# A change to a kernel

A Trainium2 kernel in raw Bass. Each change is traced through the code before it is run; then its result is given, and at the end why.

## The inputs

From the reference program:

~~~python
D_MODEL = 1024
BATCH = 1
SEQ = 256
DEPTH = 2
SC_WIDTH = D_MODEL // 2
SC_KERNEL = 3
MLA_HEADS = 8
MLA_NOPE = 64
MLA_ROPE = 32
MLA_V = 64
MLA_Q_RANK = 384
MLA_KV_RANK = 256
ROPE_BASE = 10000.0
Q_BLOCK = 128
IN_COLS = 3 * SC_WIDTH + MLA_Q_RANK + MLA_KV_RANK + MLA_ROPE
MIX_WIDTH = SC_WIDTH + MLA_HEADS * MLA_V
CONF_KERNEL = 31
CONF_WIDTH = D_MODEL
D_FF = 4 * D_MODEL
N_EVEN = (DEPTH + 1) // 2
N_ODD = DEPTH // 2
EPS = 1e-6
DEPTH_2 = 1
HEAD_DIM = 64
ROPE_THETA = 10000.0
NORM_EPS = 1e-6
NEG_INF = -1e30
DIFF_HEADS = 4
DIFF_V_DIM = 2 * HEAD_DIM
DIFF_WIDTH = DIFF_HEADS * DIFF_V_DIM
NSA_HEADS = 8
NSA_KV_GROUPS = 2
NSA_HEADS_PER_GROUP = NSA_HEADS // NSA_KV_GROUPS
NSA_WIDTH = NSA_HEADS * HEAD_DIM
KV_COLS = NSA_KV_GROUPS * HEAD_DIM
CMP_BLOCK = 32
CMP_STRIDE = 16
CMP_HIDDEN = 4 * HEAD_DIM
SLC_BLOCK = 64
SLC_TOPK = 16
WINDOW = 512
NSA_Q_BLOCK = 64
N_BRANCHES = 3
MIX_WIDTH_2 = DIFF_WIDTH + NSA_WIDTH
_drawn_inputs = setup_inputs
def setup_inputs(seed=0):
    out = dict(first_inputs(seed))
    for name, value in second_inputs(seed + 1).items():
        if name != "x":
            out[name + "_2"] = value
    return out
def setup_inputs(seed=0):
    import zlib
    import numpy as np
    out = dict(_drawn_inputs(seed))
    spreads = {}
    factors = {'even_q_norm': 8.0,
     'even_kv_norm': 7.534,
     'odd_b_pw1': 3.904,
     'odd_ln_b': 4.138,
     'lambda_q1_2': 200.0,
     'lambda_q2_2': 8.0,
     'lambda_k2_2': 8.0,
     'diff_subln_2': 3.244,
     'k_cmp_pos_2': 64.0,
     'v_cmp_pos_2': 4.585,
     'ffn_post_norm_2': 3.014,
     'lambda_k1_2': 8.0,
     'k_cmp_w1_2': 5.223,
     'k_cmp_w2_2': 5.025}
    for name, (base, spread) in spreads.items():
        noise = np.random.default_rng([zlib.crc32(name.encode()), seed]).standard_normal(out[name].shape)
        drawn = base * np.exp(spread * noise) if base else spread * noise
        out[name] = jnp.asarray(drawn.astype(out[name].dtype))
    for name, factor in factors.items():
        out[name] = (out[name] * factor).astype(out[name].dtype)
    return out
~~~

## The kernel

This version passes the check below. Parts that the changes do not touch are left out, as marked.

~~~python
from contextlib import ExitStack
import numpy as np
import concourse.bass as bass
from concourse import mybir
F32 = mybir.dt.float32
F32R = mybir.dt.float32r
BF16 = mybir.dt.bfloat16
I32 = mybir.dt.int32
ALU = mybir.AluOpType
ACT = mybir.ActivationFunctionType
AX = mybir.AxisListType.X
ds = bass.ds
P = 128
T = 256
M = T // P
D = 1024
# ... lines 17 to 21 left out
NOPE, VD, NH = 64, 64, 8
# ... lines 23 to 33 left out
DH = 4
# ... lines 35 to 42 left out
C_CNEG, C_CONE = 512, 544
C_BLK, C_FREQ = 576, 584
C_WIN = 600
C_END = 632
# ... lines 47 to 86 left out
        at = tokens[i] - (first - CONV_PAD)
        inside = (at >= 0) & (at < FFT)
        c[:, C_FWD + i * P:C_FWD + (i + 1) * P] = np.where(inside[:, None], wave(is_sin, at), 0.0)
        at = tokens[i] - first
# ... lines 91 to 116 left out
    def link(self, ins):
        self.count += 1
        ins.then_inc(self.sem, 1)
        self.eng.wait_ge(self.sem, self.count if self.turn is None else self.turn * self.per + self.count)
    def enter(self, turn, per):
        self.turn, self.per, self.at = turn, per, self.count
# ... lines 123 to 126 left out
def two_blocks(nc, a, out):
    with ExitStack() as ctx:
# ... lines 129 to 131 left out
        def S(name):
            if name not in sems:
                sems[name] = ctx.enter_context(nc.semaphore(name))
            return sems[name]
# ... lines 136 to 142 left out
        gain = [sb(f"gain{i}", [P, D]) for i in range(4)]
        cst = sb("cst", [P, C_END])
        col = sb("col", [P, 1, P])
        bc = sb("bc", [P, 1024])
        st = sb("st", [P, 192])
        arena = sb("arena", [P, 10752])
        ident = cst[:, C_ID:C_ID + P]
        causal = cst[:, C_CAUSAL:C_CAUSAL + P]
        def AR(at, *dims, p=P, p0=0):
            n = int(np.prod(dims))
            v = arena[p0:p0 + p, at:at + n]
            if len(dims) == 2:
                return v.rearrange("p (a b) -> p a b", a=dims[0])
            if len(dims) == 3:
                return v.rearrange("p (a b c) -> p a b c", a=dims[0], b=dims[1])
            if len(dims) == 4:
                return v.rearrange("p (a b c d) -> p a b c d", a=dims[0], b=dims[1], c=dims[2])
            return v
# ... lines 161 to 186 left out
        bias_rest = hl2[:, 2:4, :].rearrange("p a n -> p (a n)")
        bias_pw2, bias_dw = bias_rest[:, 0:512], bias_rest[:, 512:1024]
        sel = hl2[:, 4, 0:2 * P].rearrange("p (i t) -> p i t", i=2)
        zb = AR(0, 8, T)
        eb = AR(7152, 8, T)
        tok2 = AR(0, 2048)
        nqt = [v.rearrange("p (a b d) -> p a b d", a=4, b=3) for v in (
            gain[0][:, 0:768], AR(7168, 768))]
        nqT_swap = AR(3072, 4, T)
        p2 = [AR(768 * i, 2, 384) for i in range(2)]
        pt2 = [AR(at, 2, 384) for at in (1536, 2304, 4096, 7168)]
        od_junk = AR(7936, M, P)
        dqkT = AR(3072, 8, T)
        nqT = AR(5120, 4, T)
        kT2 = AR(6144, 2, 2, T)
        dv = AR(8192, M, 512)
        vsw = AR(9216, M, 2, 128)
        od = AR(9728, 8, P)
# ... lines 205 to 208 left out
        pcm = nrm[:, 1, 768:1024].rearrange("p (m h n) -> p m h n", m=2, h=8)
        pc = nrm[:, 0, 0:256].rearrange("p (a h m n) -> p a h m n", a=2, h=4, m=2)
# ... lines 211 to 218 left out
        gates = sb("gates", [P, M, 24])
# ... lines 220 to 232 left out
        both_gains = (gain[0][:, :], AR(8200, D))
# ... lines 234 to 239 left out
        mhalf = st[:, 4:12]
# ... lines 241 to 243 left out
        ss8, rs8 = st[:, 48:56], st[:, 56:64]
# ... lines 245 to 253 left out
        crs = st[:, 128:144]
# ... lines 255 to 344 left out
        with nc.Block() as block:
            @block.sync
            def _(sp):
                def load(n):
                    k, w, srcs = piece[n]
                    if n >= back(n):
                        sp.wait_ge(S("w_split"), n - back(n) + 1)
                    dst = pv(raw, n)
                    for i, src in enumerate(srcs):
                        part = w // len(srcs)
                        sp.dma_start(dst[:, :, i * part:(i + 1) * part], src).then_inc(S(f"landed{slot_of(n)}"), 16)
                def load_gain(s, src):
                    if s >= 4:
                        sp.wait_ge(S("gain_used"), max(s, 6) - 3)
                    sp.dma_start(gain[s % 4][:, :], src.partition_broadcast(P)).then_inc(S(f"gain{s % 4}"), 16)
                gains = [a["sandwich_gains"][i, j, :] for i in range(2) for j in range(4)] + [
                    a["attn_pre_norm_2"][0, :], a["attn_post_norm_2"][0, :],
                    a["ffn_pre_norm_2"][0, :], a["ffn_post_norm_2"][0, :]]
                for m in range(M):
                    sp.dma_start(x[:, m, :], a["x"][0, m * P:(m + 1) * P, :]).then_inc(S(f"x_in{m}"), 16)
# ... lines 365 to 370 left out
                def small(dst, src, sem="small"):
                    sp.dma_start(dst, src).then_inc(S(sem), 16)
# ... lines 373 to 399 left out
                def load_in_loop(n, i, per, src, cols=None):
                    slot = n % RING if per == 4 else (n - FIRST["ffn"]) % FF_RING
                    sp.wait_ge(S("w_split"), i * per + (n - (RING if per == 4 else FF_RING) + 1))
# ... lines 403 to 405 left out
                    sp.dma_start(dst, src).then_inc(S(f"landed{slot}"), 16)
                def load_conv():
# ... lines 408 to 414 left out
                    sp.wait_ge(S("bias_zero"), 1)
# ... lines 416 to 421 left out
                def load_mlp(layer, n0):
# ... lines 423 to 429 left out
                    with sp.Fori(1, MLP_BLOCKS) as i:
                        up(n0 + 2 - 4, i, i)
                        down(n0 + 4 - 4, i - 1, i)
                    if layer == 0:
                        load_gain(4, gains[4])
# ... lines 435 to 437 left out
                load_gain(5, gains[5])
                load_gain(6, gains[6])
                for n in range(FIRST["pw1"], FIRST["mlp1"]):
                    load(n)
                load_gain(7, gains[7])
                load_gain(8, gains[8])
                load_mlp(1, FIRST["mlp1"])
                load_gain(9, gains[9])
                load_gain(10, gains[10])
                for n in range(FIRST["w_in_2"], FIRST["ffn"]):
                    load(n)
                load_gain(11, gains[11])
                f0 = FIRST["ffn"]
                def gate_up(n, i, turn):
                    for h in range(2):
                        for g, w in enumerate((w_gate, w_up)):
                            load_in_loop(n + h, turn, 3, w[:, 4 * h:4 * h + 4, ds(i * 256, 256)], (256 * g, 256 * g + 256))
                gate_up(f0, 0, 0)
                with sp.Fori(1, FF_BLOCKS) as i:
                    gate_up(f0 - 1, i, i)
                    load_in_loop(f0 + 1, i, 3, w_down[:, ds((i - 1) * 2, 2), :])
                n = N_PIECES - 1
                sp.wait_ge(S("w_split"), n - FF_RING + 1)
                sp.dma_start(raw[slot_of(n)][:, :].rearrange("p (k n) -> p k n", k=2),
                             w_down[:, 2 * FF_BLOCKS - 2:2 * FF_BLOCKS, :]).then_inc(S(f"landed{slot_of(n)}"), 16)
                for m in range(M):
                    for h in range(2):
                        sp.wait_ge(S("x_new"), 4 * 5 + 2 * m + h + 1)
                        sp.dma_start(out[0, m * P:(m + 1) * P, 512 * h:512 * h + 512], x[:, m, 512 * h:512 * h + 512])\
                            .then_inc(S("stored"), 16)
                sp.wait_ge(S("stored"), 16 * 2 * M)
            @block.gpsimd
            def _(gp):
                me = Steps(gp, S("pool_step"))
                cursor = [0]
                def hi(n):
                    gp.wait_ge(S(f"landed{slot_of(n)}"), landed_at(n))
                    if n >= back(n):
                        gp.wait_ge(S("pe_piece"), n - back(n) + 1)
                    w = width_of(n)
                    gp.tensor_scalar(w_hi[slot_of(n)][:, 0:w], raw[slot_of(n)][:, 0:w], 1.0, 0.0,
                                     ALU.mult, ALU.add).then_inc(S("w_hi"), 1)
                def hi_until(n):
                    while cursor[0] <= min(n, N_PIECES - 1):
                        hi(cursor[0])
                        cursor[0] += 1
                def hi_in_loop(n, turn, per):
                    each = landed_at(n + per) - landed_at(n)
                    gp.wait_ge(S(f"landed{slot_of(n)}"), turn * each + landed_at(n))
                    gp.wait_ge(S("pe_piece"), turn * per + (n - back(n) + 1))
                    gp.sem_inc(S("pool_turn"), 1)
                    gp.tensor_scalar(w_hi[slot_of(n)][:, :], raw[slot_of(n)][:, :], 1.0, 0.0,
                                     ALU.mult, ALU.add).then_inc(S("w_hi"), 1)
                def hi_half(n, j):
                    gp.wait_ge(S(f"landed{n}" if j else f"front_landed{n}"), 16)
                    c = slice(1024 * j, 1024 * j + 1024)
                    ins = gp.tensor_scalar(w_hi[n][:, c], raw[n][:, c], 1.0, 0.0, ALU.mult, ALU.add)
# ... lines 495 to 498 left out
                me.link(gp.memset(mhalf, -0.5))
                squares = [0]
                def row_rsqrt(dst, sums, m, eps=EPS):
# ... lines 502 to 504 left out
                    me.link(gp.tensor_scalar(h, h, sums[:, 2 * m + 1:2 * m + 2], eps, ALU.add, ALU.add))
                    gp.tensor_tensor(dst[:, m:m + 1], h, mhalf[:, 0:1], ALU.pow).then_inc(S("rstd"), 1)
# ... lines 507 to 514 left out
                def gains_product(at, g):
                    for q in (g, g + 1):
                        gp.wait_ge(S(f"gain{q % 4}"), 16 * (q // 4 + 1))
# ... lines 518 to 545 left out
                def first_rsqrt(m):
# ... lines 547 to 549 left out
                    gp.tensor_tensor(rs_pre[:, m:m + 1], h, mhalf[:, 0:1], ALU.pow).then_inc(S("rstd"), 1)
# ... lines 551 to 556 left out
                means = ssx.rearrange("p (m h) -> p m h", m=M)[:, :, 0].unsqueeze(1).to_broadcast([P, 2, M])
                me.link(gp.tensor_scalar(eps4.rearrange("p (a m) -> p a m", a=2), means, EPS, None, ALU.mult))
# ... lines 559 to 561 left out
                me.link(gp.tensor_tensor(ss4, ss4, eps4, ALU.add))
                gp.tensor_tensor(rs4, ss4, mhalf[:, 0:4], ALU.pow).then_inc(S("lat_rstd"), 1)
                gp.wait_ge(S("first_rows"), 1)
                for i, (gate, row) in enumerate(((gate_b, first_row), (gate_c, first_row_2))):
                    gp.wait_ge(S("wide_read"), 2 * i + 2)
                    factor = row.rearrange("p m t -> p (m t)").unsqueeze(1).to_broadcast([P, 4, T])
# ... lines 568 to 587 left out
                for m in range(M):
                    gp.wait_ge(S("ln_stats"), m + 1)
                    me.link(gp.tensor_scalar(ss[:, m:m + 1], mv[:, m, 1:2], EPS, None, ALU.add))
                    gp.tensor_tensor(rstd[:, m:m + 1], ss[:, m:m + 1], mhalf[:, 0:1], ALU.pow)\
                        .then_inc(S("ln_rstd"), 1)
                gp.wait_ge(S("silu"), len(Z_GROUPS))
# ... lines 594 to 602 stand in the diff
                boundary(5, f0 - 1)
                with gp.Fori(0, FF_BLOCKS - 2) as i:
                    for j in range(3):
                        q = f0 + 3 + j
                        base = landed_at(q)
                        each = 32 if (q - f0 - 2) % 3 < 2 else 16
                        gp.wait_ge(S(f"landed{slot_of(q)}"), i * each + base)
                        gp.wait_ge(S("pe_piece"), i * 3 + (q - FF_RING + 1))
                        gp.sem_inc(S("pool_turn"), 1)
                        gp.tensor_scalar(w_hi[slot_of(q)][:, :], raw[slot_of(q)][:, :], 1.0, 0.0,
                                         ALU.mult, ALU.add).then_inc(S("w_hi"), 1)
                cursor[0] = f0 + 3 * (FF_BLOCKS - 1)
# ... lines 615 to 618 left out
            def _(dve):
                me = Steps(dve, S("dve_step"))
                link = me.link
                tt, stt, tsc = dve.tensor_tensor, dve.scalar_tensor_tensor, dve.tensor_scalar
                cursor = [0]
                def lo(n, turn=0, per=0):
                    w = width_of(n)
                    dve.wait_ge(S("w_hi"), turn * per + n + 1)
                    tt(w_lo[slot_of(n)][:, 0:w], raw[slot_of(n)][:, 0:w],
                       w_hi[slot_of(n)][:, 0:w].bitcast(F32), ALU.subtract).then_inc(S("w_split"), 1)
                def lo_until(n):
                    while cursor[0] <= min(n, N_PIECES - 1):
                        lo(cursor[0])
                        cursor[0] += 1
                def lo_half(n, half):
# ... lines 634 to 637 left out
                    ins = tt(w_lo[slot_of(n)][:, c], raw[slot_of(n)][:, c], w_hi[slot_of(n)][:, c].bitcast(F32),
# ... lines 639 to 644 left out
                def piece_done(n, turn=0, per=0):
                    dve.wait_ge(S("pe_piece"), turn * per + n + 1)
                def act_lo(src, k0, n, count, scale=1.0):
                    dve.wait_ge(S("act_hi"), count)
                    dst, high = act_hl[:, k0:k0 + n, T:2 * T], act_hl[:, k0:k0 + n, 0:T].bitcast(F32)
                    if scale == 1.0:
                        tt(dst, src, high, ALU.subtract).then_inc(S("act_lo"), 1)
# ... lines 652 to 661 left out
                def post_gain(m, h=None):
                    if m == 0:
                        g = norms[0]
                        dve.wait_ge(S("tile_out"), outs[0] + 1)
                        dve.wait_ge(S(f"gain{g % 4}"), 16 * (g // 4 + 1))
# ... lines 667 to 673 left out
                def pre_tile_1(g):
                    dve.wait_ge(S(f"gain{g % 4}"), 16 * (g // 4 + 1))
                    stt(pre_1, x[:, 1, :], rs_pre[:, 1:2], gain[g % 4][:, :], ALU.mult, ALU.mult).then_inc(S("pre_1"), 1)
# ... lines 677 to 695 left out
                def pre_tile(m, g):
                    next_rstd()
                    ssqs[0] += 4 if g else 2
                    if m == 0:
                        dve.wait_ge(S(f"gain{g % 4}"), 16 * (g // 4 + 1))
# ... lines 701 to 703 left out
                def post_add_pre(s, m, g):
                    next_rstd()
                    ssqs[0] += 4
                    if m == 0:
                        dve.wait_ge(S(f"gain{g % 4}"), 16 * (g // 4 + 1))
# ... lines 709 to 823 left out
                for i, quarter in enumerate((0.25, 0.0)):
# ... lines 825 to 832 left out
                    tsc(red, red, -3.1415925, None, ALU.max).then_inc(S("angles"), 1)
# ... lines 834 to 852 left out
                for m in range(M):
                    stt(lat[:, m, 0:QR], ps[:, ACC + 2 * m, 0:QR], rs4[:, m:m + 1], bc[:, 0:QR], ALU.mult, ALU.mult)
                    stt(lat[:, m, QR:QR + KVR], ps[:, ACC + 2 * m + 1, 0:KVR], rs4[:, 2 + m:3 + m],
                        bc[:, QR:QR + KVR], ALU.mult, ALU.mult).then_inc(S("lat_normed"), 1)
# ... lines 857 to 894 left out
                def head_max(h):
# ... lines 896 to 899 left out
                    dve.tensor_reduce(nmx[b][:, 0:2], ps[:, b, :].rearrange("p (m t) -> p m t", m=2), AX, ALU.max,
                                      negate=True).then_inc(S("row_max"), 1)
# ... lines 902 to 918 left out
                tt(gate_b, gate_b, gate_c, ALU.mult).then_inc(S("ya"), 1)
# ... lines 920 to 1029 left out
                tsc(ln_shift, mv[:, 1, 0:1], rstd[:, 1:2], -1.0, ALU.mult, ALU.mult).then_inc(S("ln_shift"), 1)
                layer_norm(0, 512, D).then_inc(S("normed"), 1)
                def z_odd(k):
                    dve.wait_ge(S("z_turned"), k + 1)
                    tsc(zb[:, k, :], z_bank(k), vcol("ln_g", k), vcol("ln_b", k), ALU.mult, ALU.add)\
                        .then_inc(S("z_odd"), 1)
                def silu(g):
                    k0, kn = Z_GROUPS[g]
                    dve.wait_ge(S("z_tanh"), g + 1)
                    stt(zb[:, k0:k0 + kn, :], eb[:, k0:k0 + kn, :], 1.0, zb[:, k0:k0 + kn, :], ALU.add, ALU.mult)\
# ... lines 1040 to 1060 left out
                lo_until(FIRST["pw2"] + 3)
                boundary_later(3, FIRST["mlp1"] - 1)
                mlp(FIRST["mlp1"], 1)
                def tab(c, m, *shape):
                    v = cst[:, c + 64 * m:c + 64 * m + 64]
                    for _ in shape:
                        v = v.unsqueeze(1)
                    return v.to_broadcast([P, *shape, 64])
                n = FIRST["w_in_2"]
                lo_until(n + 6)
                piece_done(n + 3)
                kd = tok2.rearrange("p (m a g u d) -> p m a g u d", m=2, a=4, g=2, u=2)
                for m in range(M):
                    src = tall_out(ACC, m, 768).rearrange("p (a v g d) -> p a v g d", a=3, v=2, g=2)[:, :, 0]
                    ta, tb = (t[:, 0:384].rearrange("p (a g d) -> p a g d", a=3, g=2) for t in (t1, t2))
                    link(rope(kd[:, m, 0:3, :, 0, :], src, tab(C_COS, m, 3, 2), tab(C_SIN, m, 3, 2), ta, tb, HD // 2))
                    link(tt(kd[:, m, 0:3, :, 1, :], ta, tb, ALU.add))
# ... lines 1078 to 1084 stand in the diff
                    ins = tt(kcv_of(par, 1), turned_windows(par), kcv_of(par, 0).bitcast(F32), ALU.subtract)
                tt(kcv[:, :, 1, 256:272], pos_cols, kcv[:, :, 0, 256:272].bitcast(F32), ALU.subtract)\
                    .then_inc(S("kcv_lo"), 1)
                def rope_heads(src, m, heads, dst):
                    src = src.rearrange("p (h d) -> p h d", d=HD)
                    ta, tb = (t[:, 0:heads * HD].rearrange("p (h d) -> p h d", d=HD) for t in (t1, t2))
                    link(rope(dst, src, tab(C_COS, m, heads), tab(C_SIN, m, heads), ta, tb, HD // 2))
                lo_until(n + 10)
# ... lines 1093 to 1098 left out
                lo_until(n + 13)
                def rope_queries_2(m):
                    piece_done(n + 11)
                    src = ps[:, ACC + 2 + m, :].rearrange("p (a b d) -> p a b d", a=4, b=2)
                    ta, tb = (t[:, 0:512].rearrange("p (a b d) -> p a b d", a=4, b=2) for t in (t1, t2))
                    link(rope(nqt[m][:, :, 0:2, :], src, tab(C_COS, m, 4, 2), tab(C_SIN, m, 4, 2), ta, tb, HD // 2))
                    link(tt(nqt[m][:, :, 2, :], ta[:, :, 0, :], tb[:, :, 0, :], ALU.add))
                    dve.sem_inc(S("nq_roped"), 1)
                def compressed_hidden():
                    dve.wait_ge(S("hid_tanh"), 1)
                    link(stt(hid_kv, hid_th, 1.0, ps[:, ACC + 1, 0:120], ALU.add, ALU.mult))
                    for c in range(2):
                        ins = dve.tensor_copy(
                            hidrep[:, c].rearrange("p (g r) n -> p g r n", g=2)[:, :, :, 0:15],
                            hidv[:, c, :].rearrange("p (g n) -> p g n", g=2).unsqueeze(2).to_broadcast([P, 2, 4, 15]))
                    ins.then_inc(S("hidc"), 1)
                HEADS = DH + NH
                pcv = nrm[:, 0, 0:256].rearrange("p (r n) -> p r n", n=16)[:, :, 0:15]
                def row_max(u):
                    b, bank = u % 2, score_bank(u)
                    dve.wait_ge(S("att_scores"), u + 1)
                    if u >= 2:
                        dve.wait_ge(S("att_exp"), u - 1)
                    dve.tensor_reduce(nmx[b][:, 0:2], ps[:, bank:bank + 2, 0:128], AX, ALU.max, negate=True)
                    dve.tensor_reduce(nmx[b][:, 2:4], ps[:, bank:bank + 2, 128:384], AX, ALU.max, negate=True)\
                        .then_inc(S("att_max"), 1)
                def weigh(u):
                    b = u % 2
                    dve.wait_ge(S("att_exp"), u + 1)
                    if 4 <= u < DH + 4:
                        dve.wait_ge(S("od"), u - 3)
                    link(dve.reciprocal(rinv[u % 4], rsum[b]))
                    if u < DH:
                        link(stt(cf[b][:, 0:2], rsum[b].rearrange("p (m a) -> p m a", m=2)[:, :, 0], lamn[:, :],
                                 rinv[u % 4].rearrange("p (m a) -> p m a", m=2)[:, :, 1], ALU.mult, ALU.mult))
                        for m, c in enumerate((slice(0, 128), slice(128, 384))):
                            ins = stt(p2[b][:, 0, c], p2[b][:, 1, c], cf[b][:, m:m + 1], p2[b][:, 0, c],
                                      ALU.mult, ALU.add)
                    else:
                        h = u - DH
                        gt = gates[:, :, 3 * h + 1:3 * h + 3]
                        link(tt(cf[b].rearrange("p (m a) -> p m a", m=2), rinv[u % 4].rearrange("p (m a) -> p m a", m=2),
                                gt, ALU.mult))
                        for m, c in enumerate((slice(0, 128), slice(128, 384))):
                            for a_ in range(2):
                                ins = tsc(p2[b][:, a_, c], p2[b][:, a_, c], cf[b][:, 2 * m + a_:2 * m + a_ + 1], None,
                                          ALU.mult)
                    ins.then_inc(S("att_probs"), 1)
                def compressed_kv():
                    dve.wait_ge(S("cmp_kv"), 1)
                    tsc(kcT, ps[:, ACC + 1, 128:158], 0.5, None, ALU.mult).then_inc(S("kcT"), 1)
                    stt(vsel, ps[:, ACC + 1, 192:256].unsqueeze(1).to_broadcast([P, 8, 64]), 0.5,
                        cst[:, C_BLK:C_BLK + 8].unsqueeze(2).to_broadcast([P, 8, 64]), ALU.mult, ALU.mult)\
                        .then_inc(S("vsel"), 1)
                def compressed_shift():
                    dve.wait_ge(S("cscores"), 1)
                    neg = cst[:, C_CNEG:C_CNEG + 32].rearrange("p (m n) -> p m n", m=2)[:, :, 0:15]
                    for par in range(2):
                        ins = tt(pc[:, par, :, :, 0:15],
                                 ps[:, UP + par, 0:128].rearrange("p (h m n) -> p h m n", h=4, m=2)[:, :, :, 0:15],
                                 neg.unsqueeze(1).to_broadcast([P, 4, 2, 15]), ALU.add)
                    ins.then_inc(S("cscores_read"), 1)
                    dve.wait_ge(S("cscores_read"), 1)
                    link(dve.tensor_reduce(cmx, pcv, AX, ALU.max))
                    tt(pcv, pcv, cmx.unsqueeze(2).to_broadcast([P, 16, 15]), ALU.subtract).then_inc(S("cshift"), 1)
# ... lines 1164 to 1194 stand in the diff
                row_max(DH + 1)
                weigh(DH)
                compressed_shift()
                row_max(DH + 2)
                weigh(DH + 1)
                row_max(DH + 3)
                compressed_weigh()
# ... lines 1202 to 1221 stand in the diff
                pair_low_2(3)
                boundary(5, FIRST["ffn"] - 1)
                f0 = FIRST["ffn"]
                def silu_gate(i):
                    for j in range(2):
                        dve.wait_ge(S("ff_half"), 2 * i + j + 1)
                        dst = (gsum, usum)[j]
                        tt(dst, ps[:, UP + 2 * j:UP + 2 * j + 2, 0:T], htmp[:, 2 * j:2 * j + 2, :], ALU.add)\
                            .then_inc(S("ff_sum"), 1)
                    dve.wait_ge(S("ff_tanh"), i + 1)
                    link(stt(gsum, esum, 1.0, gsum, ALU.add, ALU.mult))
                    tt(hb[:, 0:2, :], gsum, usum, ALU.mult).then_inc(S("ff_hidden"), 1)
# ... lines 1234 to 1237 left out
                lo_until(f0 + 2)
                silu_gate(0)
                lo_until(f0 + 3)
                ff_lo(0)
                with dve.Fori(0, FF_BLOCKS - 2) as i:
                    me.enter(i, 1)
                    lo(f0 + 4, i, 3)
                    lo(f0 + 5, i, 3)
                    silu_gate(i + 1)
                    lo(f0 + 6, i, 3)
                    ff_lo(i + 1)
                me.leave(FF_BLOCKS - 2)
                cursor[0] = f0 + 4 + 3 * (FF_BLOCKS - 2)
                lo_until(N_PIECES - 1)
# ... lines 1252 to 1260 left out
            def _(act):
                me = Steps(act, S("act_step"))
                link = me.link
# ... lines 1264 to 1271 left out
                def piece_done(n, turn=0, per=0):
                    act.wait_ge(S("pe_piece"), turn * per + n + 1)
# ... lines 1274 to 1276 left out
                def hi(n):
                    act.wait_ge(S(f"landed{slot_of(n)}"), landed_at(n))
                    act.wait_ge(S("pe_piece"), n - back(n) + 1)
                    act.wait_ge(S("w_hi"), n)
                    w = width_of(n)
                    f(w_hi[slot_of(n)][:, 0:w], raw[slot_of(n)][:, 0:w], ACT.Copy).then_inc(S("w_hi"), 1)
# ... lines 1283 to 1416 left out
                def pair_out(h, sem, bank, k0):
                    act.wait_ge(S(sem), h + 1)
                    act_high(ps[:, bank, 0:T].unsqueeze(1), k0, 1)
                def prob_turned(h):
                    act.wait_ge(S("probs_turned"), h + 1)
# ... lines 1422 to 1425 left out
                def head_exp(h):
                    b = h % 2
                    act.wait_ge(S("row_max"), h + 1)
                    if h >= 3:
                        act.wait_ge(S("probs_turned"), h - 2)
# ... lines 1431 to 1580 left out
                hi(n + 14)
                def hidden_out():
                    piece_done(FIRST["cmp"] + 3)
                    f(hpre, ps[0:67, ACC, :].rearrange("p (a n) -> p a n", a=2), ACT.Copy).then_inc(S("hpre"), 1)
                def queries_turned(swap):
                    for j in range(2):
                        act.wait_ge(S("nq_turned"), 2 * swap + j + 1)
                        f((nqT, nqT_swap)[swap][:, 2 * j:2 * j + 2, :], ps[:, ACC + 2 + j, :].rearrange("p (h t) -> p h t", h=2), ACT.Copy,
                          scale=HD ** -0.5).then_inc(S("nqT"), 1)
                def diff_out(u):
                    act.wait_ge(S("att_out"), u + 1)
                    scale = [rinv[u % 4][:, 2 * m:2 * m + 1] for m in range(M)]
                    for m in range(M):
                        f(od[:, 2 * u + m, :], ps[:, UP + 3, m * P:(m + 1) * P], ACT.Copy, scale=scale[m])
                    for m in range(M):
                        ins = f(od_junk[:, m, :], ps[:, UP + 3, m * P:(m + 1) * P], ACT.Square, scale=scale[m],
                                accum_out=ss8[:, 2 * u + m:2 * u + m + 1])
                    ins.then_inc(S("od"), 1)
                HEADS = DH + NH
                def exponentials(u):
                    b, bank = u % 2, score_bank(u)
                    act.wait_ge(S("att_max"), u + 1)
                    if u >= 2:
                        act.wait_ge(S("att_turned"), u - 1)
                    for m, c in enumerate((slice(0, 128), slice(128, 384))):
                        for j in range(2):
                            k = 2 * m + j
                            ins = f(p2[b][:, j, c], ps[:, bank + j, c], ACT.Exp, bias=nmx[b][:, k:k + 1],
                                    accum_out=rsum[b][:, k:k + 1])
                    ins.then_inc(S("att_exp"), 1)
                def probs_turned(u):
                    act.wait_ge(S("att_turned"), u + 1)
                    if u >= DH + 4:
                        act.wait_ge(S("att_out"), DH + (u - DH) // 2 - 1)
                    elif 2 <= u < DH + 2:
                        act.wait_ge(S("att_out"), u - 1)
                    if u < DH:
                        f(pt2[u % 2][:, 0, :], ps[:, UP + 2, 0:384], ACT.Copy).then_inc(S("att_pT"), 1)
                    else:
# ... lines 1620 to 1666 stand in the diff
                f0 = FIRST["ffn"]
                def gate_half(i, turn):
                    for j in range(2):
                        if j == 0:
                            act.wait_ge(S("front_out"), 2 * MLP_BLOCKS + i + 1)
                        else:
                            piece_done(f0 + 1 if turn is None else f0 + 3, 0 if turn is None else turn, 3)
# ... lines 1674 to 1686 left out
                with act.Fori(0, FF_BLOCKS - 2) as i:
                    gate_half(i + 1, i)
                    piece_done(f0 + 4, i, 3)
# ... lines 1690 to 1696 left out
            def _(pe):
# ... lines 1698 to 1701 left out
                def keep_warm(bank, n):
                    for _ in range(n):
                        mm(ps[:, bank, :], mask_id[:, :], mask_neg[:, :].unsqueeze(1).to_broadcast([P, 4, P]), True, True)
# ... lines 1705 to 1710 left out
                def wide(n, bank, lhs_k0, moving, first, last, k, cols, turn_=0, per=0, read=None, out=False):
# ... lines 1712 to 1731 left out
                    ins.then_inc(S("pe_piece"), 1)
                def tall(n, bank, lhs, lhs_k0, first, last, k, cols, turn_=0, per=0, tiles=range(M), free=True, half=None, apart=2, split=512, low_last=False, k_waits=None):
# ... lines 1734 to 1756 left out
                    if free:
                        ins.then_inc(S("pe_piece"), 1)
# ... lines 1759 to 1787 left out
                def wide_by_tile(n, turn_bank, out=False, halves_between=False):
# ... lines 1789 to 1813 left out
                    for c in range(4):
                        low_part(n, slice(0, T), (c,))
                        ins = low_part(n + 1, slice(0, T), (c,))
                        if c == 3:
                            ins.then_inc(S("pe_piece"), 2)
# ... lines 1819 to 1857 left out
                for h in range(2):
# ... lines 1859 to 1874 left out
                    ins.then_inc(S("pe_piece"), 1)
# ... lines 1876 to 1926 left out
                def turn_head(h):
# ... lines 1928 to 1936 left out
                    ins.then_inc(S("probs_turned"), 1)
# ... lines 1938 to 2026 left out
                def pw(b, h):
# ... lines 2028 to 2031 left out
                    ins.then_inc(S("pe_piece"), 1)
# ... lines 2033 to 2084 left out
                pw_part(n, 0, 1, PW_BANKS[0][1], (2,)).then_inc(S("pe_piece"), 1)
# ... lines 2086 to 2090 left out
                ins.then_inc(S("pe_piece"), 1)
# ... lines 2092 to 2125 left out
                for m in range(M):
# ... lines 2127 to 2134 left out
                    for j in range(4):
# ... lines 2136 to 2138 left out
                        if m == 1 and j < 2:
                            narrow(j, 1, True).then_inc(S("pe_piece"), 1)
                lows[0] += TILE_LOWS
                for j in range(2, 4):
                    arrived(n + j)
                    narrow(j, 0, True)
                    narrow(j, 1, True).then_inc(S("pe_piece"), 1)
# ... lines 2146 to 2170 left out
                def compress(q):
                    a_, h = q // 2, q % 2
                    n = FIRST["cmp"] + q
                    if q == 0:
                        pe.wait_ge(S("dv"), 1)
                    arrived(n)
                    for kk in range(8):
                        at = 8 * h + kk
                        win = kcv[:, a_].rearrange("p i w -> p (i w)")[:, at:at + 529:8]
                        c = slice(256 * a_, 256 * a_ + 256)
                        mm(ps[0:67, ACC, c], win, piece_of(w_hi, n)[:, kk, :], at == 0, False)
                        ins = mm(ps[0:33, ACC, c], win[:, 0:33], piece_of(w_lo, n)[:, kk, :], False, at == 15)
                    ins.then_inc(S("pe_piece"), 1)
                def turn_hidden():
                    pe.wait_ge(S("hpre"), 1)
                    pe.wait_ge(S("dv"), 2)
                    for a_ in range(2):
                        for c in range(2):
                            at = 60 * a_ + 30 * c
                            ins = mm(ps[:, ACC + 1, at:at + 30], hpre[:, a_, c * P:(c + 1) * P],
                                     cst[0:67, C_WIN:C_WIN + 30], True, True)
                    ins.then_inc(S("hid_turned"), 1)
                def turn_queries(swap):
                    pe.wait_ge(S("nq_roped"), 2)
                    for h in range(4):
                        if swap and h % 2 == 0:
                            pe.wait_ge(S("nqT"), h // 2 + 1)
                        for m in range(M):
                            ins = turn(ps[:, ACC + 2 + h // 2, (h % 2) * T + m * P:(h % 2) * T + (m + 1) * P],
                                       nqt[m][:, h].rearrange("p b d -> p (b d)")[:, HD * swap:HD * swap + P])
                        if h % 2:
                            ins.then_inc(S("nq_turned"), 1)
# ... lines 2203 to 2215 left out
                def scores_of(u):
                    if u == 0:
                        pe.wait_ge(S("mask"), 1)
                        pe.wait_ge(S("dqkT"), 3)
                    elif u < DH:
                        pe.wait_ge(S("att_exp"), u)
                    elif u == DH:
                        pe.wait_ge(S("nqT"), 4)
                        pe.wait_ge(S("hpre"), 1)
                    elif u == DH + 1:
                        pe.wait_ge(S("vsel"), 1)
                    else:
                        pe.wait_ge(S("att_exp"), u - 1)
                    if u < DH:
                        pairs = [(dqkT[64 * j:64 * j + 64, u, :], dqkT[64 * j:64 * j + 64, 4 + u, :]) for j in range(2)]
                    else:
                        h = u - DH
                        pairs = [((nqT if j == h % 2 else nqT_swap)[64 * j:64 * j + 64, h // 2, :],
                                  kT2[64 * j:64 * j + 64, j, h // 4, :]) for j in range(2)]
                    ins = causal_scores(score_bank(u), pairs)
                    ins.then_inc(S("att_scores"), 1)
                def turn_of(u):
                    pe.wait_ge(S("att_probs"), u + 1)
                    if u < DH:
                        pe.wait_ge(S("dqkT"), 4)
                        if u:
                            pe.wait_ge(S("att_pT"), u)
                        ins = turn_probs(UP + 2, p2[u % 2][:, 0, :])
                    else:
                        if u == DH:
                            pe.wait_ge(S("cscores_read"), 1)
                        else:
                            pe.wait_ge(S("att_pT"), u)
                        for j in range(2):
                            ins = turn_probs(4 + j, p2[u % 2][:, j, :])
                    ins.then_inc(S("att_turned"), 1)
                def out_of(u):
                    pe.wait_ge(S("att_pT"), u + 1)
                    if u:
                        pe.wait_ge(S("od"), u)
                    pt = pt2[u % 2][:, 0, :]
                    o = ps[:, UP + 3, :]
                    mm(o[:, 0:128], pt[:, 0:128], dv[:, 0, u * P:(u + 1) * P], True, True)
                    mm(o[:, 128:256], pt[:, 128:256], dv[:, 0, u * P:(u + 1) * P], True, False)
                    ins = mm(o[:, 128:256], pt[:, 256:384], dv[:, 1, u * P:(u + 1) * P], False, True)
                    ins.then_inc(S("att_out"), 1)
                def out_of_pair(p):
# ... lines 2263 to 2277 left out
                    ins.then_inc(S("att_out"), 1)
# ... lines 2279 to 2299 left out
                def turn_compressed():
                    pe.wait_ge(S("pcm"), 1)
                    pe.wait_ge(S("od"), DH)
                    for m in range(M):
                        ins = turn(ps[:, UP + 3, m * P:(m + 1) * P], pcm[:, m].rearrange("p h n -> p (h n)"))
                    ins.then_inc(S("pcm_turned"), 1)
                query_block(0)
# ... lines 2307 to 2343 stand in the diff
                turn_of(DH + 5)
                out_of_pair(1)
                pe.wait_ge(S("o_normed"), 1)
                pe.wait_ge(S("att_exp"), DH + 7)
                for h in range(DH):
                    for m in range(M):
                        ins = turn(turned(ACC + 2, h, 1)[:, 0, m * P:(m + 1) * P], od[:, 2 * h + m, :])
                    if h % 2:
                        ins.then_inc(S("turned"), 1)
                turn_of(DH + 6)
                out_of_pair(2)
                turn_of(DH + 7)
# ... lines 2356 to 2361 left out
                f0 = FIRST["ffn"]
# ... lines 2363 to 2367 left out
                wide_by_tile(f0, ACC, out=True)
                gate_up(f0 + 2, 0, 0)
                pe.wait_ge(S("ff_lo"), 1)
                tall(f0 + 4, ACC, hl2, 0, True, False, 2, 1024)
                with pe.Fori(1, FF_BLOCKS - 2) as i:
                    gate_up(f0 + 2, i, 3)
                    pe.wait_ge(S("ff_lo"), i + 1)
                    tall(f0 + 4, ACC, hl2, 0, False, False, 2, 1024, i, 3)
                gate_up(f0 + 2, FF_BLOCKS - 2, 3)
# ... lines 2377 to 2386 left out
                ninth(1, 1).then_inc(S("pe_piece"), 1)
                tenth(1, 1).then_inc(S("pe_piece"), 1)
# ... lines 2389 to 2402 left out
~~~

## The check

Each version is built for the chip and then run in the instruction-level simulator with its race detector on. The run must end, and the outputs must be finite and agree with the reference within bounds. A version can fail by a data race, a semaphore race, a deadlock, NaN or inf, wrong values, a read of memory that it has not written, or a refusal by the build. The simulator fills memory that was never written with NaN and refuses most reads of bytes that still belong to an earlier tile.

## Change 1, to the kernel above

~~~diff
--- before.py
+++ after.py
@@ -594,9 +594,34 @@
                 gains_product(1, 5)
                 boundary(3, FIRST["mlp1"] - 1)
                 mlp(FIRST["mlp1"], 1)
+                gate_one, weighed = (bc[:, at:at + 256].rearrange("p (a h m n) -> p a h m n", a=2, h=4, m=2)[:, :, :, :, 0:15]
+                                     for at in (0, 256))
+                gp.wait_ge(S("gates"), 1)
+                one = cst[:, C_CONE:C_CONE + 32].rearrange("p (m n) -> p m n", m=2)[:, :, 0:15]
+                gv = gates[:, :, :].rearrange("p m (h a b) -> p a h m b", a=2, b=3)
+                for par in range(2):
+                    ins = gp.tensor_tensor(gate_one[:, par], one.unsqueeze(1).to_broadcast([P, 4, 2, 15]),
+                                           gv[:, par, :, :, 0].unsqueeze(3).to_broadcast([P, 4, 2, 15]), ALU.mult)
+                me.link(ins)
+                gp.wait_ge(S("cscores_read"), 1)
+                me.link(gp.memset(pcm, 0.0))
+                gp.wait_ge(S("cexp"), 1)
+                for par in range(2):
+                    ins = gp.tensor_tensor(weighed[:, par], pc[:, par, :, :, 0:15], gate_one[:, par], ALU.mult)
+                me.link(ins)
+                gp.wait_ge(S("crs"), 1)
+                crv = crs.rearrange("p (a h m) -> p a h m", a=2, h=4)
+                pmv = pcm.rearrange("p m (h a) n -> p a h m n", a=2)
+                for par in range(2):
+                    ins = gp.tensor_tensor(pmv[:, par, :, :, 0:15], weighed[:, par],
+                                           crv[:, par].unsqueeze(3).to_broadcast([P, 4, 2, 15]), ALU.mult)
+                ins.then_inc(S("pcm"), 1)
                 gp.wait_ge(S("od"), DH)
                 me.link(gp.tensor_scalar(ss8, ss8, 1.0 / P, EPS, ALU.mult, ALU.add))
-                gp.tensor_tensor(rs8, ss8, mhalf, ALU.pow).then_inc(S("diff_rstd"), 1)
+                me.link(gp.tensor_tensor(rs8, ss8, mhalf, ALU.pow))
+                for i in range(8):
+                    ins = gp.tensor_scalar(od[:, i, :], od[:, i, :], rs8[:, i:i + 1], None, ALU.mult)
+                ins.then_inc(S("o_normed"), 1)
                 cursor[0] = FIRST["w_out_2"] + 4
                 gp.wait_ge(S("w_hi"), cursor[0])
                 f0 = FIRST["ffn"]
@@ -1078,7 +1103,8 @@
                 dve.sem_inc(S("roped"), 1)
                 lo_until(n + 7)
                 dve.wait_ge(S("gate_e"), 1)
-                link(tsc(gates[:, :, :], gates[:, :, :], 1.0, 0.5, ALU.add, ALU.mult))
+                tsc(gates[:, :, :], gates[:, :, :], 1.0, 0.5, ALU.add, ALU.mult).then_inc(S("gates"), 1)
+                dve.wait_ge(S("gates"), 1)
                 lo_until(n + 9)
                 dve.wait_ge(S("kcv_hi"), 1)
                 for par in range(2):
@@ -1164,31 +1190,23 @@
                 def compressed_weigh():
                     dve.wait_ge(S("cexp"), 1)
                     link(dve.tensor_reduce(crs, pcv, AX, ALU.add))
-                    link(dve.reciprocal(crs, crs))
-                    crv = crs.rearrange("p (a h m) -> p a h m", a=2, h=4)
-                    gv = gates[:, :, :].rearrange("p m (h a b) -> p a h m b", a=2, b=3)
-                    for par in range(2):
-                        ins = tt(crv[:, par], crv[:, par], gv[:, par, :, :, 0], ALU.mult)
-                    link(ins)
-                    link(tt(pcv, pcv, crs.unsqueeze(2).to_broadcast([P, 16, 15]), ALU.mult))
-                    link(dve.memset(pcm, 0.0))
-                    pmv = pcm.rearrange("p m (h a) n -> p a h m n", a=2)
-                    one = cst[:, C_CONE:C_CONE + 32].rearrange("p (m n) -> p m n", m=2)[:, :, 0:15]
-                    for par in range(2):
-                        ins = tt(pmv[:, par, :, :, 0:15], pc[:, par, :, :, 0:15],
-                                 one.unsqueeze(1).to_broadcast([P, 4, 2, 15]), ALU.mult)
-                    ins.then_inc(S("pcm"), 1)
+                    dve.reciprocal(crs, crs).then_inc(S("crs"), 1)
                 def pair_low_2(p):
                     his[0] += 1
                     act_lo(ps[:, 6 + p % 2, 0:T].unsqueeze(1), 4 + p, 1, his[0])
-                for u in range(3):
-                    row_max(u)
-                    lo_until(n + 14 + u)
-                    weigh(u)
-                    if u < 2:
-                        rope_queries_2(u)
+                row_max(0)
+                lo_until(n + 14)
+                weigh(0)
+                rope_queries_2(0)
+                row_max(1)
+                rope_queries_2(1)
+                lo_until(n + 15)
+                row_max(2)
+                weigh(1)
+                lo_until(n + 16)
+                weigh(2)
+                compressed_hidden()
                 row_max(3)
-                compressed_hidden()
                 compressed_kv()
                 row_max(DH)
                 weigh(3)
@@ -1202,20 +1220,22 @@
                 weigh(DH + 2)
                 dve.wait_ge(S("pcm_turned"), 1)
                 dve.tensor_copy(pcT, ps[:, UP + 3, 0:256]).then_inc(S("pcT"), 1)
-                for u in range(DH + 4, HEADS):
-                    row_max(u)
-                    if u < HEADS - 1:
-                        weigh(u - 1)
-                dve.wait_ge(S("diff_rstd"), 1)
-                tt(od, od, rs8.unsqueeze(2).to_broadcast([P, 8, P]), ALU.mult).then_inc(S("o_normed"), 1)
-                weigh(HEADS - 2)
+                row_max(DH + 4)
+                weigh(DH + 3)
+                row_max(DH + 5)
+                weigh(DH + 4)
+                row_max(DH + 6)
+                weigh(DH + 5)
+                row_max(DH + 7)
                 pair_low_2(0)
-                weigh(HEADS - 1)
+                weigh(DH + 6)
+                weigh(DH + 7)
                 for j in range(2):
                     his[0] += 1
                     dve.wait_ge(S("act_hi"), his[0])
                     stt(act_hl[:, 2 * j:2 * j + 2, T:2 * T], turned(ACC + 2, 2 * j, 2), subln,
                         act_hl[:, 2 * j:2 * j + 2, 0:T].bitcast(F32), ALU.mult, ALU.subtract).then_inc(S("act_lo"), 1)
+                lo_until(n + 17)
                 pair_low_2(1)
                 pair_low_2(2)
                 lo_until(n + 19)
@@ -1620,47 +1640,51 @@
                         f(pt2[(u - DH) % 4], ps[:, 4:6, 0:384], ACT.Copy).then_inc(S("att_pT"), 1)
                 exponentials(0)
                 hi(n + 15)
+                exponentials(1)
                 probs_turned(0)
-                exponentials(1)
                 hi(n + 16)
+                hi(n + 17)
+                queries_turned(0)
+                exponentials(2)
+                hidden_out()
+                probs_turned(1)
                 diff_out(0)
-                probs_turned(1)
-                exponentials(2)
-                diff_out(1)
-                hidden_out()
-                queries_turned(0)
                 act.wait_ge(S("hid_turned"), 1)
                 f(hid_th, ps[:, ACC + 1, 0:120], ACT.Tanh, scale=0.5).then_inc(S("hid_tanh"), 1)
                 queries_turned(1)
+                diff_out(1)
+                exponentials(3)
                 probs_turned(2)
-                exponentials(3)
                 exponentials(DH)
                 diff_out(2)
+                exponentials(DH + 1)
                 probs_turned(3)
-                exponentials(DH + 1)
                 act.wait_ge(S("cshift"), 1)
                 pcv = nrm[:, 0, 0:256].rearrange("p (r n) -> p r n", n=16)[:, :, 0:15]
                 f(pcv, pcv, ACT.Exp).then_inc(S("cexp"), 1)
-                diff_out(3)
                 probs_turned(DH)
                 exponentials(DH + 2)
+                diff_out(3)
+                probs_turned(DH + 1)
                 exponentials(DH + 3)
-                probs_turned(DH + 1)
-                for u in range(DH + 4, HEADS):
-                    probs_turned(u - 2)
-                    exponentials(u)
-                    if u == HEADS - 2:
-                        pair_out(DH, "att_out", 6, 4)
+                probs_turned(DH + 2)
+                exponentials(DH + 4)
+                exponentials(DH + 5)
+                probs_turned(DH + 3)
+                pair_out(DH, "att_out", 6, 4)
+                probs_turned(DH + 4)
+                exponentials(DH + 6)
+                probs_turned(DH + 5)
+                exponentials(DH + 7)
                 for j in range(2):
                     turns[0] += 1
                     act.wait_ge(S("turned"), turns[0])
                     act_high(turned(ACC + 2, 2 * j, 2), 2 * j, 2, subln)
+                probs_turned(DH + 6)
+                hi(n + 18)
                 pair_out(DH + 1, "att_out", 7, 5)
-                probs_turned(HEADS - 2)
-                hi(n + 17)
-                hi(n + 18)
+                probs_turned(DH + 7)
                 pair_out(DH + 2, "att_out", 6, 6)
-                probs_turned(HEADS - 1)
                 hi(n + 19)
                 pair_out(DH + 3, "att_out", 7, 7)
                 boundary(5, FIRST["ffn"] - 1)
@@ -2307,37 +2331,37 @@
                 scores_of(0)
                 query_block(1)
                 scores_of(1)
+                compress(0)
                 turn_of(0)
-                compress(0)
-                out_of(0)
                 compress(1)
+                compress(2)
                 scores_of(2)
-                turn_of(1)
-                compress(2)
-                out_of(1)
                 turn_queries(0)
                 compress(3)
+                turn_of(1)
+                turn_queries(1)
+                out_of(0)
+                turn_hidden()
                 scores_of(3)
-                turn_hidden()
-                turn_queries(1)
-                turn_of(2)
+                out_of(1)
                 compressed_kv()
                 scores_of(DH)
+                turn_of(2)
+                scores_of(DH + 1)
                 out_of(2)
-                scores_of(DH + 1)
                 turn_of(3)
                 compressed_scores()
                 scores_of(DH + 2)
+                turn_of(DH)
                 out_of(3)
-                turn_of(DH)
                 scores_of(DH + 3)
                 turn_of(DH + 1)
                 scores_of(DH + 4)
                 turn_compressed()
+                turn_of(DH + 2)
                 scores_of(DH + 5)
-                turn_of(DH + 2)
+                turn_of(DH + 3)
                 out_of_pair(0)
-                turn_of(DH + 3)
                 scores_of(DH + 6)
                 turn_of(DH + 4)
                 scores_of(DH + 7)
~~~

### Trace

1. The diff, in order.
- Pool: new views `gate_one`, `weighed` on `bc` columns 0:256 and 256:512; waits on `gates`, `cscores_read`, `cexp`, `crs`; writes `pcm` and increments `pcm`; scales `od` by `rs8` and increments `o_normed`, replacing `diff_rstd`.
- Vector: `gates` becomes a semaphore increment plus a wait.
- Vector `compressed_weigh`: shrinks to a reduce and a reciprocal, incrementing `crs`.
- Vector opening loop: unrolled, with `rope_queries_2(1)` and `compressed_hidden` moved.
- Vector tail: the `od` product leaves, `weigh` calls move, `lo_until(n + 17)` is explicit.
- Scalar: `exponentials`, `probs_turned`, `diff_out`, `queries_turned`, `hidden_out` and `hi(n + 17)`, `hi(n + 18)` reordered.
- PE: `compress`, `turn_queries`, `scores_of`, `turn_of`, `out_of` reordered. `turn_queries(1)` now precedes `scores_of(3)`.

2. Pool views. 256 columns split as a=2, h=4, m=2 give n=16, of which 0:15 is used; both views end at column 512 of 1024. All operands are SBUF (`cst`, `gates`, `nrm`, `bc`, `crs`), so the rule that GpSimd cannot reach PSUM is kept. `gate_one` is written and linked before `weighed` reads it, and `weighed` is linked before the `pcm` product. The latest other use of `bc` may stand in omitted lines; the printed one, in `lat`, is much earlier.

3. `pcm` and `crs`. Does Pool read `pc` before the exponential is written? `gp.wait_ge(S("cexp"), 1)` closes that. Does it read `crs` before the reciprocal? `dve.reciprocal(crs, crs).then_inc(S("crs"), 1)` and `gp.wait_ge(S("crs"), 1)` close that. The memset writes `nrm[:, 1, 768:1024]`, disjoint from `pc` in `nrm[:, 0, 0:256]`, and is linked before the product. PE's `turn_compressed` waits `pcm`, which follows all of these.

4. `od`. Pool waits `od` at DH = 4, so all four `diff_out` calls have finished. `ss8` and `rs8` are each linked before use. Eight scalings each touch their own `od[:, i, :]`; only the last increments, and Pool executes them in a queue. The Trainium skill says core k may run ahead on its own 16 partitions, but completion needs all eight cores. PE waits `o_normed` before reading. No Vector access to `od` remains.

5. `gates`. The Vector increment reaches 1, its own wait meets it, and Pool waits for 1. The replaced link covered `weigh`'s later Vector reads; the new wait covers them too.

6. Progress through the start. The four-piece loop period with static `n % RING` suggests four slots; the constant itself is omitted. `hi(n + 16)` and `hi(n + 17)` would then need pieces n+12 and n+13 consumed, which are `compress(0)` and `compress(1)`, taking `cmp` as n+12. PE runs `compress(0)`, `turn_of(0)`, `compress(1)`, `compress(2)`; `turn_of(0)` needs `att_probs` 1. Vector reaches `weigh(0)` after lo n+14, whose `hi(n + 14)` comes before `exponentials(0)`. `scores_of(2)` needs `att_exp` 2, and `exponentials(1)` is ahead on Scalar. `turn_queries(0)` needs `nq_roped` 2, and `rope_queries_2(1)` precedes `row_max(2)`. No cycle appears here.

7. Progress onward. `turn_queries(1)` needs `nqT` 1 and 2, given by `queries_turned(0)`, which precedes everything else Scalar waits on PE for. `out_of(0)` needs `att_pT` 1, from `probs_turned(0)`. `turn_hidden` needs `hpre`, from `hidden_out` after `compress(3)`. `scores_of(3)` needs `att_exp` 3, from `exponentials(2)`, all ahead. `row_max(3)` follows `compressed_hidden`, which needs `hid_tanh`, and Scalar reaches that after `diff_out(0)`. Still no cycle.

8. Memory behind the PE reorder. The arena views read: `dqkT = AR(3072, 8, T)`, words 3072 to 5119, and `nqT_swap = AR(3072, 4, T)`, words 3072 to 4095. So `nqT_swap` lies on `dqkT` chunks 0 to 3, the queries of the four differential heads. `scores_of(u)` for u < 4 reads `dqkT[64 * j:64 * j + 64, u, :]`; for u = 3 that is words 3840 to 4095, over both partition halves.

9. Question: is the write of `nqT_swap` ordered after `scores_of(3)` reads chunk 3? The writer is Scalar's `queries_turned(1)`. For j = 0 it waits `nq_turned` ≥ 3 and writes chunks 0 and 1, words 3072 to 3583. For j = 1 it waits `nq_turned` ≥ 4 and writes `[:, 2:4, :]`, words 3584 to 4095. That includes 3840 to 4095.

10. In the earlier order PE ran `scores_of(3)`, `turn_hidden()`, `turn_queries(1)`. Matmuls complete in program order on PE, so `nq_turned` ≥ 3 implied the chunk 3 read was over. In the new order PE runs `turn_queries(1)`, `out_of(0)`, `turn_hidden()`, `scores_of(3)`. `nq_turned` reaches 4 before `scores_of(3)` is issued, so that wait no longer implies anything about it.

11. Could another Scalar wait supply the order? Before `queries_turned(1)` Scalar waits: `att_turned` 2 (`turn_of(1)`, earlier on PE), `att_out` 1 (`out_of(0)`, earlier), `hid_turned` 1 (`turn_hidden`, earlier). The first wait that implies `att_scores` 4 is `att_out` 2 in `diff_out(1)`, which stands after `queries_turned(1)` on Scalar. In the other direction, `scores_of(3)` waits only `att_exp` 3, from `exponentials(2)`, before the write. So neither access is ordered before the other. Chunks 0 to 2 are safe, their scores being issued before `turn_queries(1)`.

12. Timing after `hid_turned`: Scalar does one 120-column Tanh, then two copies, while PE starts `scores_of(3)` at once. Values may well survive on a typical run, yet nothing guarantees it; the overlap of the 256-word chunk stays unordered on every schedule.

13. Remaining places. `pt2[2]` at 4096 to 4863 overlaps key chunks 4 to 6 of `dqkT`; its first write is `probs_turned(DH + 2)`, after all differential scores. `exponentials(u)` waits `att_turned` u−1, covering `p2` and `rsum` reuse. In the tail, `hi(n + 18)` needs of PE only earlier compress pieces. No earlier failure shows.

14. Weighing: the Pool handoffs close by their semaphores and no cycle was found. The one fault is the Scalar write of `nqT_swap` chunk 3 against the PE read of `dqkT` chunk 3, missing an ordering on every schedule. The forecast is that the race detector reports a data race in the arena at words 3840 to 4095; wrong values are a distant second.

Verdict before the run: it fails with a data race (chance of passing: 4 in 100).

### Result

The version failed with a data race.

~~~text
RaceCondition: Single-core race (core 0)
WRITE(arena) without proper synchronization with prior op READ(arena) which is PE instruction #3358, but this WRITE is only synchronized with PE instructions through #3357.
Prior Instruction I-5737 :  PE Matmult wait:S[att_exp]>=3 out=[dt.float32@ps_set+2048:[[4096, 128], [1, 128]]] in=[dt.float32@arena_set+4864:[[10752, 64], [1, 128]], dt.float32@arena_set+3840:[[10752, 64], [1, 128]]] start_tensor_calc=True stop_tensor_calc=False tile_size=(64, 128) tile_position=(0, 0) 
Current Instruction I-2593 : ACT Activation wait:S[nq_turned]>=4 out=[dt.float32@arena_set+3584:[[10752, 128], [1, 512]]] in=[dt.float32@ps_set+1536:[[4096, 128], [1, 512]], 0, 0.125, 0] func=ActivationFunctionType.Copy  update:S[nqT]++1
~~~

## Trying a fix

Steps 9 to 11 found this: PE #3358 is `scores_of(3)` (`att_exp` ≥ 3) reading arena 3840; the Activation writing 3584 is `queries_turned(1)`, j = 1 (`nq_turned` ≥ 4). Issuing `scores_of(3)` before `turn_queries(1)` makes the existing wait cover the read.

~~~diff
--- before.py
+++ after.py
@@ -2340,8 +2340,8 @@
                 compress(3)
                 turn_of(1)
+                scores_of(3)
                 turn_queries(1)
                 out_of(0)
                 turn_hidden()
-                scores_of(3)
                 out_of(1)
                 compressed_kv()
~~~

`nq_turned` ≥ 3 again follows the read of query chunk 3. No cycle appears: `scores_of(3)` needs `exponentials(2)`, which needs only `turn_queries(0)`, `turn_of(0)` and `row_max(2)`, all reachable first. Its score bank is freed by the same `att_exp` wait, and no count changes. The remaining risk is a fault that this one hid, most likely another user of `bc` or `nrm` in a left-out line. Chance of passing: 85 in 100.

The patched version passed the check.

The run confirms that the race is gone and nothing else fails in the simulator; it was not run on a chip. The patch cures the fault: `turn_queries(1)`, `out_of(0)` and `turn_hidden()` give up their place ahead of `scores_of(3)`, whose `att_exp` wait now holds them. Moving Scalar's `queries_turned(1)` behind `exponentials(3)` would also order the write. The forecast's "needs only" is false: `hi(n + 16)` and `hi(n + 17)` also precede `exponentials(2)` on Scalar, and they wait for landed pieces and for `pe_piece`. Its score bank claim guesses at the left-out `score_bank`.

## Why change 1 failed

The deciding rule, from the code and the message: of PE's own work, a semaphore that PE increments covers only what PE ran up to its increment. Before the change `scores_of(3)` stood ahead of `turn_queries(1)`, and matmuls complete in program order (Trainium skill, TensorE page), so `nq_turned` covered the read.

The result on a chip can be wrong (not run): the skill's overview calls unsynchronised access to the same memory a real hazard. If the copy lands first, differential head 3 scores with the wrong queries.

The trace in hindsight. Right forecast, right cause: steps 8 to 11 decided it. Step 7 claims falsely that `queries_turned(0)` "precedes everything else Scalar waits on PE for". Before it Scalar waits `att_turned` ≥ 1 in `probs_turned(0)` and `pe_piece` in `hi(n + 16)` and `hi(n + 17)`. No cycle follows, since `turn_of(0)` and the compress pieces stand earlier on PE. Step 2 is false where it ends both views at column 512: `gate_one` ends at 256 and only `weighed` at 512. Step 6 guessed four slots and `cmp` at n + 12; those constants are left out. The trace named no second fault. The patched version keeps the Pool handoffs and the rest of the reordering, so the simulator raises no objection to them; that settles nothing about the chip.

To carry over. When a change moves a PE read behind another PE step whose semaphore releases a writer on another engine, list the views that overlap the read and check that some wait before the write still reaches past that read.
